# A change to a kernel

A Trainium2 kernel in raw Bass. Each change is traced through the code before it is run; then its result is given, and at the end why.

## The inputs

From the reference program:

~~~python
D_MODEL = 1024
BATCH = 1
SEQ = 128
DEPTH = 1
DEC_BATCH = 1
DEC_SEQ = 512
PAST_LEN = 128
GRID_W = 64
EPS = 1e-6
MLA_HEADS = 8
MLA_NOPE = 64
MLA_ROPE = 32
MLA_V = 64
Q_LORA = 256
KV_LORA = 128
ROPE_BASE = 10000.0
ATTN_BLOCK = 128
RET_HEADS = 4
RET_DK = 128
RET_DV = 128
RET_CHUNK = 64
MIX_A = MLA_HEADS * MLA_V
MIX_B = RET_HEADS * RET_DV
IN_SIZES = (Q_LORA, KV_LORA, MLA_ROPE, RET_HEADS * RET_DK, RET_HEADS * RET_DK, MIX_B, MIX_B, D_MODEL, D_MODEL)
D_IN = Q_LORA + KV_LORA + MLA_ROPE + 2 * RET_HEADS * RET_DK + 2 * MIX_B + 2 * D_MODEL
PEER_HEADS = 8
PEER_DQ = 256
N_KEYS = 128
N_EXPERTS = N_KEYS * N_KEYS
PEER_TOPK = 16
PEER_BLOCK = 128
kernel_name = 'hybrid_mla_retention_peer_diffusion_step'
~~~

The reference program's inputs, by name, type and shape:

~~~text
x_prompt: float32 [1, 128, 1024]
x_sample: float32 [1, 512, 1024]
c: float32 [1, 1024]
cache_ckv: float32 [1, 1, 128, 128]
cache_krope: float32 [1, 1, 128, 32]
state_ret_fwd: float32 [1, 1, 4, 128, 128]
state_ret_bwd: float32 [1, 1, 4, 128, 128]
c_ctx: float32 [1024]
w_mod: float32 [1, 1024, 6144]
b_mod: float32 [1, 6144]
norm_mix: float32 [1, 1024]
norm_ffn: float32 [1, 1024]
norm_final: float32 [1024]
w_in: float32 [1, 1024, 4512]
q_norm: float32 [1, 256]
kv_norm: float32 [1, 128]
w_uq: float32 [1, 256, 768]
w_ukv: float32 [1, 128, 1024]
ret_logit_fwd: float32 [1, 4]
ret_logit_bwd: float32 [1, 4]
ret_gn: float32 [1, 512]
w_up_a: float32 [1, 512, 1024]
w_up_b: float32 [1, 512, 1024]
w_o: float32 [1, 1024, 1024]
peer_wq: float32 [1, 1024, 2048]
peer_keys1: float32 [1, 8, 128, 128]
peer_keys2: float32 [1, 8, 128, 128]
peer_u: float32 [1, 16384, 1024]
peer_v: float32 [1, 16384, 1024]
~~~

## The kernel

This version passes the check below. Parts that the changes do not touch are left out, as marked.

~~~python
from contextlib import ExitStack
import numpy as np
import concourse.bass as bass
from concourse import mybir
F32 = mybir.dt.float32
U32 = mybir.dt.uint32
F16 = mybir.dt.float16
BF16 = mybir.dt.bfloat16
ACT = mybir.ActivationFunctionType
ALU = mybir.AluOpType
AX = mybir.AxisListType
P = 128
# ... lines 13 to 15 left out
N = NCTX + NLAT
NT = N // P
# ... lines 18 to 21 left out
HEADS, NOPE, ROPE, VD = 8, 64, 32, 64
QK = NOPE + ROPE
ATT_SCALE = QK ** -0.5
RH, DK = 4, 128
# ... lines 26 to 32 left out
M_CQ, M_CKV, M_KR, M_RQ, M_RK, M_RV, M_RG, M_GATE, M_END = 0, 2, 3, 4, 8, 12, 16, 20, 36
# ... lines 34 to 38 left out
GATE_UP = 2.0 ** 14
# ... lines 40 to 60 left out
    def __init__(self, eng, sem, n=0):
        self.eng, self.sem, self.n = eng, sem, n
# ... lines 63 to 66 left out
def build(nc, a, outs):
    y_prompt, y_sample, new_ckv, new_kr, new_sf, new_sb = outs
    gates_d = nc.dram_tensor("gates_scratch", (16, P, N), F32, kind="Internal").ap()
    scores_d = nc.dram_tensor("scores_scratch", (NT, P, 16 * NK), F32, kind="Internal").ap()
    x2_d = nc.dram_tensor("x2_scratch", (NT, P, D), F32, kind="Internal").ap()
    act_d = nc.dram_tensor("act_scratch", (NK, P, NLAT), F32, kind="Internal").ap()
    wgt_d = nc.dram_tensor("wgt_scratch", (P, NLAT // WB, NK * WB), F32, kind="Internal").ap()
    with ExitStack() as top:
# ... lines 75 to 89 left out
        Q_UP, Q_U = M_END // 4, M_END // 4 + KC
        def two_power(link, total, tmp, inv, scale):
            link(nc.vector.tensor_scalar(tmp.bitcast(U32), total.bitcast(U32), 1, 0x3F800000,
                                         ALU.logical_shift_right, ALU.bitwise_and))
            link(nc.vector.tensor_scalar(inv, tmp, 2.0 ** 50, 2.0 ** -70, ALU.mult, ALU.max))
            return nc.vector.reciprocal(scale, inv)
# ... lines 96 to 100 left out
        class Linear:
            def __init__(self, ctx, tag, w_dram):
                self.tag, self.w, self.ps, self.total_ps = tag, w_dram, None, None
# ... lines 104 to 115 left out
            def sem(self, what, b):
                return s(f"{self.tag}_{what}{b}")
            @staticmethod
            def scales(q):
                return {Q_UP: (1, 2), Q_UP + 1: (1, 2), Q_UP + 2: (3,), Q_UP + 3: (3,)}.get(q, (0,)) if isinstance(q, int) else (0,)
            def inverses(self, q):
                return sum(len(self.scales(i)) for i in range(q)) if isinstance(q, int) else q + 2
            def load(self, sp, q, b):
                sp.wait_ge(self.sem("split", b), q)
                sp.dma_start(self.raw[b][:, :, :].rearrange("p k m -> p (k m)"),
                             self.w[bass.ds(4 * q + b, 1)].rearrange("o p m -> p (o m)")
                             ).then_inc(self.sem("loaded", b), 16)
            def square(self, act, q, b):
                act.wait_ge(self.sem("loaded", b), 16 * q + 16)
                act.wait_ge(self.sem("total", b // 2), q)
                act.wait_ge(self.sem("square", (b + 3) % 4), q + (b > 0))
                nc.scalar.activation(self.junk[:], self.raw[b][:], ACT.Square, accum_out=self.ssq[:, b:b + 1]
                                     ).then_inc(self.sem("square", b), 1)
            def total(self, pe, q, g):
                pe.wait_ge(self.sem("square", 2 * g), q + 1)
                pe.wait_ge(self.sem("square", 2 * g + 1), q + 1)
                pe.wait_ge(self.sem("scaled", 1 - g), q + g)
                nc.tensor.matmul(self.total_ps[:, 2 * g:2 * g + 2], ones[:], self.ssq[:, 2 * g:2 * g + 2],
                                 start=True, stop=True).then_inc(self.sem("total", g), 1)
            def scale(self, dve, q, g):
                c = slice(2 * g, 2 * g + 2)
                dve.wait_ge(self.sem("total", g), q + 1)
                for b in (2 * g, 2 * g + 1):
                    dve.wait_ge(self.sem("split", b), q)
                    dve.wait_ge(self.sem("inverse", b), self.inverses(q))
                link = Chain(dve, self.sem("chain", g), 2 * q)
                two_power(link, self.total_ps[:, c], self.tmp[:, c], self.inv[:, c], self.wsc[:, c]
                          ).then_inc(self.sem("scaled", g), 1)
            def inverse(self, dve, q, b):
                dve.wait_ge(self.sem("scaled", b // 2), q + 1)
# ... lines 151 to 154 left out
            def inverse_act(self, act, q, b):
                act.wait_ge(self.sem("scaled", b // 2), q + 1)
                nc.scalar.activation(self.out_inv[:, 0, b:b + 1], self.inv[:, b:b + 1], ACT.Copy, scale=hinv[:, 0:1]
                                     ).then_inc(self.sem("inverse", b), 1)
            def head(self, act, q, b):
                act.wait_ge(self.sem("scaled", b // 2), q + 1)
                act.wait_ge(self.sem("product", b), q)
                nc.scalar.activation(self.hi[b][:], self.raw[b][:], ACT.Copy, scale=self.wsc[:, b:b + 1]
                                     ).then_inc(self.sem("head", b), 1)
            def rest(self, dve, q, b):
                dve.wait_ge(self.sem("scaled", b // 2), q + 1)
                dve.wait_ge(self.sem("head", b), q + 1)
                nc.vector.scalar_tensor_tensor(out=self.lo[b][:], in0=self.raw[b][:], scalar=self.wsc[:, b:b + 1],
                                               in1=self.hi[b][:], op0=ALU.mult, op1=ALU.subtract
                                               ).then_inc(self.sem("split", b), 1)
# ... lines 170 to 203 left out
            def act_slab(self, act, q, b, left=2):
                if (to := self.ahead(q, b, 3, left)):
                    self.head(act, *to)
                if (to := self.ahead(q, b, 5, left)):
                    self.square(act, *to)
            def dve_before(self, dve, q, b, left=2, inverse=True):
                if b % 2 and (to := self.ahead(q, b, 3, left)):
                    self.scale(dve, to[0], to[1] // 2)
                if inverse and (to := self.ahead(q, b, 1, left)):
                    self.inverse(dve, *to)
            def dve_after(self, dve, q, b, left=2):
                if (to := self.ahead(q, b, 3, left)):
                    self.rest(dve, *to)
# ... lines 217 to 219 left out
            def pe_before(self, pe, q, b, left=2):
                if b % 2 and (to := self.ahead(q, b, 3, left)):
                    self.total(pe, to[0], to[1] // 2)
# ... lines 223 to 225 left out
        class Second:
            def __init__(self, ctx):
# ... lines 228 to 249 left out
                self.sum, self.tmp, self.inv, self.scale = (sb(ctx, f"vp_{n}", [P, 2, 2]) for n in ("sum", "tmp", "inv", "scale"))
                self.yinv = sb(ctx, "vp_yinv", [P, 2])
                self.total_ps = None
# ... lines 253 to 259 left out
            def load(self, sp, i, gp):
                sp.wait_ge(s(f"vp_v_split{gp}"), VG * i)
                sp.dma_start(self.v_raw[gp][:, :, :].rearrange("p c d -> p (c d)"),
                             a["v"][:, bass.ds((2 * i + gp) * VG * D, VG * D)]).then_inc(s(f"vp_ld_v{gp}"), 16)
                sp.wait_ge(s(f"vp_a_split{gp}"), VG * i)
                sp.dma_start(self.w_raw[gp][:, :, :], wgt_d[:, :, bass.ds((2 * i + gp) * VG * WB, VG * WB)]
                             ).then_inc(s(f"vp_ld_w{gp}"), 16)
                sp.dma_start(self.g_act[gp][:, :, :], act_d[bass.ds((2 * i + gp) * VG, VG)].rearrange("c p n -> p c n")
                             ).then_inc(s(f"vp_ld_a{gp}"), 16)
# ... lines 269 to 283 left out
            def heads_v(self, act, i, gp):
                act.wait_ge(s(f"vp_scaled{gp}"), i + 1)
                for c_ in range(VG):
                    nc.scalar.activation(self.v_hi[gp][:, c_, :], self.v_raw[gp][:, c_, :], ACT.Copy,
                                         scale=self.scale[:, gp, 0:1]).then_inc(s(f"vp_v_head{gp}"), 1)
            def heads_a(self, act, i, gp):
                act.wait_ge(s(f"vp_scaled{gp}"), i + 1)
                for c_ in range(VG):
                    nc.scalar.activation(self.a_hi[gp][:, c_, :], self.g_act[gp][:, c_, :], ACT.Copy,
                                         scale=self.scale[:, gp, 1:2]).then_inc(s(f"vp_a_head{gp}"), 1)
# ... lines 294 to 303 left out
            def total(self, pe, i, gp):
                pe.wait_ge(s(f"vp_sq{gp}"), 2 * i + 2)
                pe.wait_ge(s(f"vp_scaled{gp}"), i)
                nc.tensor.matmul(self.total_ps[:, gp, :], ones[:], self.sum[:, gp, :], start=True, stop=True
                                 ).then_inc(s(f"vp_total{gp}"), 1)
            def scales(self, dve, i, gp):
                link = Chain(dve, s(f"vp_chain{gp}"), 2 * i)
                dve.wait_ge(s(f"vp_total{gp}"), i + 1)
                two_power(link, self.total_ps[:, gp, :], self.tmp[:, gp, :], self.inv[:, gp, :], self.scale[:, gp, :]
# ... lines 313 to 316 left out
            def split_v(self, dve, i, gp, c_):
                dve.wait_ge(s(f"vp_v_head{gp}"), VG * i + c_ + 1)
                nc.vector.scalar_tensor_tensor(out=self.v_lo[gp][:, c_, :], in0=self.v_raw[gp][:, c_, :],
                                               scalar=self.scale[:, gp, 0:1], in1=self.v_hi[gp][:, c_, :],
                                               op0=ALU.mult, op1=ALU.subtract).then_inc(s(f"vp_v_split{gp}"), 1)
            def split_a(self, dve, i, gp, c_):
                dve.wait_ge(s(f"vp_a_head{gp}"), VG * i + c_ + 1)
                nc.vector.scalar_tensor_tensor(out=self.a_lo[gp][:, c_, :], in0=self.g_act[gp][:, c_, :],
                                               scalar=self.scale[:, gp, 1:2], in1=self.a_hi[gp][:, c_, :],
# ... lines 326 to 342 left out
        lin = Linear(hidden, "lin", a["w_all"])
        C_MIX, C_FFN, C_QN, C_KVN, C_GN, C_LOG = 0, 8, 16, 18, 19, 23
        with ExitStack() as mixer:
# ... lines 346 to 362 left out
            def norm_dve(dve, link, tag, ps, wrk, c_norm, m_shift, m_scale, k, total):
# ... lines 364 to 378 left out
                act_scale(dve, link, k, total, tag + "_scaled")
                split_dve(dve, tag, k)
            def total_pe(pe, tag, total, k, n):
                pe.wait_ge(s(tag + "_hsq"), n)
                nc.tensor.matmul(total, ones[:], hsum[:, k, 0:n], start=True, stop=True).then_inc(s(tag + "_total"), 1)
            def split_act(act, tag, k):
                act.wait_ge(s(tag + "_scaled"), 1)
                for kc in range(KC):
                    nc.scalar.activation(h_hi[:, kc, :], act_buf[:, kc, :], ACT.Copy, scale=hscale[:, k:k + 1]
# ... lines 388 to 404 left out
            with ExitStack() as keep:
# ... lines 406 to 416 left out
                with ExitStack() as c1:
# ... lines 418 to 442 left out
                    lin.ps, lin.total_ps = banks, ps_tot[:, :]
                    nq, gq = M_END // 4, M_GATE // 4
                    total = ps_n[:, 0, 400:400 + KC]
# ... lines 446 to 459 left out
                    def _(sp):
# ... lines 461 to 463 left out
                        for i in range(NMW):
# ... lines 465 to 469 left out
                            if i == 7:
                                for b in range(4):
                                    lin.load(sp, 0, b)
                        for b in range(3):
                            lin.load(sp, 1, b)
# ... lines 475 to 479 left out
                        def step(q):
                            for b in range(4):
                                lin.load(sp, q, b)
                        lin.load(sp, 1, 3)
# ... lines 484 to 488 left out
                    def _(act):
# ... lines 490 to 497 left out
                        for b in (0, 1):
                            lin.square(act, 0, b)
                        for b in (0, 1):
                            lin.head(act, 0, b)
                        for b in (2, 3):
                            lin.square(act, 0, b)
                        lin.head(act, 0, 2)
                        norm_act(act, "n1", 0)
                        lin.square(act, 1, 0)
# ... lines 507 to 540 left out
                        def slab(q, b, left):
                            lin.act_slab(act, q, b, left)
                            if q >= gq:
# ... lines 544 to 547 left out
                                nc.scalar.activation(halves(gate[b]), lin.out(b), ACT.Sigmoid,
                                                     scale=lin.out_inv[:, 0, b:b + 1]
# ... lines 550 to 555 left out
                    def _(dve):
                        link = Chain(dve, s("dve1"))
                        nc.vector.memset(csil, 0.0).then_inc(s("csil0"), 1)
                        for i in range(NMW):
# ... lines 560 to 567 left out
                            if i in (10, 13):
                                lin.scale(dve, 0, (i - 10) // 3)
                            if i in (11, 12, 14):
                                lin.rest(dve, 0, min(i - 11, 2))
# ... lines 572 to 576 left out
                        norm_dve(dve, link, "n1", None, None, C_MIX, 0, KC, 0, total)
# ... lines 578 to 680 left out
                    def _(pe):
# ... lines 682 to 690 left out
                        for i in range(NMW):
# ... lines 692 to 704 left out
                            if i in (10, 11):
                                lin.total(pe, 0, i - 10)
                        gather(NMW - 1)
                        total_pe(pe, "n1", total, 0, KC)
# ... lines 709 to 779 left out
                with ExitStack() as c2:
                    W = NLAT + 384
                    CTX, UNITS = 2, 2 + HEADS
# ... lines 783 to 787 left out
                    st_out = flat_p[:, 2 * N:2 * N + 2 * RH * DK].rearrange("p (g h d) -> p g h d", g=2, h=RH)
                    dmat = [b[:, :, :].rearrange("p k m -> p (k m)")[:, 0:W] for b in lin.raw]
                    steps = [lin.junk[:, :, :].rearrange("p k m -> p (k m)").bitcast(F32), sb(c2, "steps1", [P, NLAT])]
                    ksteps = sb(c2, "ksteps", [P, 2 * RH])
                    state = sb(c2, "state", [P, 2, RH, DK])
                    inv_e = ckv[:, 512:512 + P]
                    rv_tok = sb(c2, "rv_tok", [P, NT, 512])
# ... lines 795 to 806 left out
                    halfmax = flat_p[:, W:W + 8 * UNITS].rearrange("p (u k) -> p u k", k=8)
                    rowmax = flat_p[:, W + 8 * UNITS:W + 12 * UNITS].rearrange("p (u k) -> p u k", k=4)
# ... lines 809 to 811 left out
                    pr = pb(c2, "pr", [P, 512])
                    rs = pb(c2, "rs", [P, 512])
                    ry = pb(c2, "ry", [P, 512])
                    PIECES = RH * NT
                    def max_at(u, part=0):
                        return u if u < CTX else CTX + 8 * (u - CTX) + part
                    def key_at(u, k=0):
                        return u if u < CTX else CTX + 5 * (u - CTX) + k
                    def done(u):
                        return key_at(u + 1)
                    def ctx_heads(u):
                        return [u + 2 * i for i in range(4)]
                    def slots(body):
                        for u in range(CTX, UNITS):
                            for k in range(5):
                                body(u, k, 5 * (u - CTX - 1) + k)
                    def out_of(h_x, p):
# ... lines 829 to 834 stand in the diff
                        for dst, name in ((steps[0], "steps0"), (steps[1][:], "steps1"), (ksteps[:], "ksteps"), (state[:], "state"),
                                          (inv_e, "inv_k"), (rel[0], "rel0"), (msk[0], "msk0"),
                                          (rel[1], "rel1"), (msk[1], "msk1")):
                            sp.dma_start(dst, a[name]).then_inc(s("ret_ld"), 16)
# ... lines 839 to 844 stand in the diff
                        def negate(u):
                            act.wait_ge(s("rows"), u + 1)
                            if u < CTX:
                                dst = q_h[QK:QK + 1, u:HEADS:2, 0:NCTX]
                                src = pr[QK:QK + 1, :].rearrange("p (i n) -> p i n", i=4)
                            else:
                                dst, src = q_h[QK:QK + 1, u - CTX, NCTX:N], pr[QK:QK + 1, :]
                            nc.scalar.activation(dst, src, ACT.Copy, scale=-1.0).then_inc(s("qrow"), 1)
                        def exponent(u, k=0):
                            i = key_at(u, k)
                            act.wait_ge(s("s_mm"), i + 1)
                            if i >= 4:
                                act.wait_ge(s("a_mm"), i - 3)
                            nc.scalar.activation(p_t[i % 4][:], pa[i % 2][:], ACT.Exp, scale=ATT_SCALE
                                                 ).then_inc(s("exp"), 1)
                        def take(u):
                            p, g = u // 2, u % 2
                            act.wait_ge(s("a_mm"), done(u))
# ... lines 863 to 870 left out
                        def decays(h):
                            for g in (0, 1):
                                if h:
                                    act.wait_ge(s("dmat"), h)
                                nc.scalar.activation(dec[g], rel[g], ACT.Exp, scale=lg[:, RH * g + h:RH * g + h + 1]
                                                     ).then_inc(s("dec"), 1)
                        def query_decays(h):
                            for g in (0, 1):
                                if h:
                                    act.wait_ge(s("ret_st"), h)
                                nc.scalar.activation(qdec[g][:], steps[g][:, :], ACT.Exp,
                                                     scale=lg[:, RH * g + h:RH * g + h + 1]).then_inc(s("qexp"), 1)
                        for h in range(RH):
                            nc.scalar.activation(proj[:, M_RG + h, :], proj[:, M_RG + h, :], ACT.Silu).then_inc(s("silu_g"), 1)
                        act.wait_ge(s("lg_abs"), 1)
                        nc.scalar.activation(lgw[:, 1, :], lgw[:, 0, :], ACT.Exp, scale=-1.0).then_inc(s("lg_exp"), 1)
# ... lines 887 to 897 left out
                        def body(u, k, i):
# ... lines 899 to 904 left out
                            if k == 2 and u + 1 < UNITS:
                                negate(u + 1)
                            if u == CTX and k < 3:
                                decays(k + 1)
                            if i % NT == NT - 2 and i < PIECES - 2:
                                query_decays((i + 2) // NT)
                            h = u - CTX - 3
                            if k == 4 and 0 <= h < RH:
                                act.wait_ge(s("centred"), h + 1)
                                nc.scalar.activation(t, y_t[:, h, :], ACT.Square).then_inc(s("gn_sq"), 1)
                            h = u - CTX - 4
                            if k == 1 and 0 <= h < RH:
                                act.wait_ge(s(f"gn{h}_var"), 1)
                                nc.scalar.activation(root, var, ACT.Abs_reciprocal_sqrt).then_inc(s(f"gn{h}_root"), 1)
                            if k == 3 and 0 <= h < RH:
                                act.wait_ge(s("ret_out"), h + 1)
                                nc.scalar.activation(h_lo[:, RH + h, :].bitcast(BF16), y_t[:, h, :], ACT.Square,
# ... lines 922 to 929 stand in the diff
                                                 ).then_inc(s("ret_hi"), 1)
                        high(UNITS // 2 - 1)
                    @block.vector
                    def _(dve):
                        link = Chain(dve, s("dve2"))
                        V = nc.vector
                        x = cols[:, C_LOG:C_LOG + 8]
                        def maximum(u, part=0):
                            i = max_at(u, part)
                            dve.wait_ge(s("m_mm"), i + 1)
                            if u < CTX:
                                V.tensor_reduce(rowmax[:, u, :], pm[i % 2][:, :].rearrange("p (i n) -> p i n", i=4),
                                                AX.X, ALU.max).then_inc(s("m_read"), 1)
                            else:
# ... lines 944 to 961 left out
                        def turned(k):
                            dve.wait_ge(s("turned3"), k + 1)
                            dst = rv_tok[:, k, :] if k < NT else rk_tok
# ... lines 965 to 975 left out
                        def mask(i):
                            h, j = i // NT, i % NT
# ... lines 978 to 980 left out
                            if i >= 2:
                                dve.wait_ge(s("ret_av"), i - 1)
                            n, c0 = (NCTX, 384) if j == 0 else (NLAT, 384 - P * (j - 1))
                            V.scalar_tensor_tensor(out=scm[i % 2][:, 0:n], in0=rs[:, 0:n], scalar=RET_SCALE,
                                                   in1=dmat[h][:, c0:c0 + n], op0=ALU.mult, op1=ALU.mult
                                                   ).then_inc(s("ret_masked"), 1)
# ... lines 987 to 999 left out
                        act_scale(dve, link, 1, pr[:, 400:400 + NALL // P], "att_scaled")
# ... lines 1001 to 1019 left out
                        dve.wait_ge(s("turned3_read"), NT + 1)
                        dve.wait_ge(s("kst_exp"), 1)
                        for g in (0, 1):
                            for h in range(RH):
                                cs = slice(h * DK, h * DK + DK)
                                V.tensor_scalar(kdec[g][:, cs], rk_tok[:, cs], ksteps[:, RH * g + h:RH * g + h + 1],
                                                RET_SCALE, ALU.mult, ALU.mult).then_inc(s("kdec"), 1)
                        for g in (0, 1):
                            for h in range(RH):
                                k = g * RH + h
# ... lines 1030 to 1032 left out
                        def body(u, k, i):
                            h = u - CTX - 4
                            if k == 1 and 0 <= h < RH:
# ... lines 1036 to 1040 left out
                            if u + 2 < UNITS and k < 4:
# ... lines 1042 to 1045 left out
                            if 0 <= i < PIECES:
                                mask(i)
                            if i % NT == 1 and 0 < i < PIECES:
                                dve.wait_ge(s("ret_av"), i)
                                V.tensor_copy(y_t[:, i // NT, 0:NCTX], ry[:, 0:NCTX]).then_inc(s("y_ctx"), 1)
                            if i % NT == 0 and 0 < i <= PIECES:
                                dve.wait_ge(s("ret_av"), i)
                                V.tensor_copy(y_t[:, i // NT - 1, NCTX:N], ry[:, :]).then_inc(s("y_lat"), 1)
                            if u == CTX and k < 3:
                                decay_matrix(k + 1)
                            if i % NT == NT - 1 and i < PIECES - 1:
                                query_decays((i + 1) // NT)
# ... lines 1058 to 1066 left out
                            if k == 2 and 0 <= h < RH:
                                dve.wait_ge(s(f"gn{h}_root"), 1)
                                link(V.tensor_tensor(t, root, root, ALU.mult))
                                link(V.tensor_tensor(t, t, var, ALU.mult))
                                link(V.tensor_scalar(t, t, -0.5, 1.5, ALU.mult, ALU.add))
                                link(V.tensor_tensor(r, root, t, ALU.mult))
                                link(V.scalar_tensor_tensor(out=y_t[:, h, :], in0=y_t[:, h, :],
                                                            scalar=cols[:, C_GN + h:C_GN + h + 1],
                                                            in1=r, op0=ALU.mult, op1=ALU.mult))
                                dve.wait_ge(s("silu_g"), h + 1)
                                V.tensor_tensor(y_t[:, h, :], y_t[:, h, :], proj[:, M_RG + h, :], ALU.mult
                                                ).then_inc(s("ret_out"), 1)
                            h = u - CTX - 3
                            if k == 4 and 0 <= h < RH:
                                dve.wait_ge(s("gn_mean"), h + 1)
                                dve.wait_ge(s("y_lat"), h + 1)
                                dve.wait_ge(s("y_ctx"), h + 1)
                                for half in (0, 1):
                                    cs = slice(half * NH2, half * NH2 + NH2)
                                    ins = V.tensor_tensor(y_t[:, h, cs], y_t[:, h, cs], pm[half][:, 0:NH2], ALU.subtract)
                                ins.then_inc(s("centred"), 1)
# ... lines 1088 to 1093 stand in the diff
                        act_scale(dve, link, 2, pr[:, 400:400 + RH], "ret_scaled")
                        for h in range(RH):
                            dve.wait_ge(s("ret_hi"), h + 1)
                            V.scalar_tensor_tensor(out=h_lo[:, RH + h, :], in0=y_t[:, h, :], scalar=hscale[:, 2:3],
# ... lines 1098 to 1103 stand in the diff
                            i = max_at(u, part)
                            if i >= 2:
                                pe.wait_ge(s("m_read"), i - 1)
                            if u < CTX:
                                for j, h in enumerate(ctx_heads(u)):
                                    last = nc.tensor.matmul(pm[i % 2][:, j * P:j * P + P], q_h[0:QK, h, 0:NCTX],
                                                            k_h[0:QK, h, 0:NCTX], start=True, stop=True)
                            else:
                                h, q0, k0 = u - CTX, NCTX + (part // 2) * P, NCTX + (part % 2) * NH2
                                last = nc.tensor.matmul(pm[i % 2][:, 0:NH2], q_h[0:QK, h, q0:q0 + P], k_h[0:QK, h, k0:k0 + NH2],
                                                        start=True, stop=True)
                            last.then_inc(s("m_mm"), 1)
                        def rows(u):
                            if u < CTX:
                                pe.wait_ge(s("m_read"), u + 1)
                            else:
                                pe.wait_ge(s("maxed"), u - CTX + 1)
                            if u:
                                pe.wait_ge(s("qrow"), u)
                            if u == CTX:
                                pe.wait_ge(s("att_scaled"), 1)
                            for j in range(4):
                                last = nc.tensor.matmul(pr[QK:QK + 1, j * P:j * P + P], rowmax[:, u, j:j + 1], ident[:],
                                                        start=True, stop=True, tile_position=(0, QK))
                            last.then_inc(s("rows"), 1)
                        def score(u, k=0):
                            i = key_at(u, k)
                            if i >= 2:
                                pe.wait_ge(s("exp"), i - 1)
                            if k == 0:
                                pe.wait_ge(s("qrow"), u + 1)
# ... lines 1135 to 1143 left out
                        def attend(u, k=0):
                            i = key_at(u, k)
# ... lines 1146 to 1155 left out
                            last.then_inc(s("a_mm"), 1)
                        def turn(k):
                            if k >= 2:
                                pe.wait_ge(s("turned3_read"), k - 1)
                            for h in range(RH):
                                src = proj[:, M_RV + h, k * P:k * P + P] if k < NT else proj[:, M_RK + h, 0:P]
                                last = nc.tensor.transpose((rs, ry)[k % 2][:, h * P:h * P + P], src, ident[:])
                            last.then_inc(s("turned3"), 1)
                        def ret_score(i):
                            h, j = i // NT, i % NT
                            if i:
                                pe.wait_ge(s("ret_masked"), i)
# ... lines 1168 to 1170 left out
                        def ret_values(i):
                            h, j = i // NT, i % NT
                            pe.wait_ge(s("ret_masked"), i + 1)
                            v = rv_tok[:, j, h * DK:h * DK + DK]
                            if j == 0:
                                if h:
                                    pe.wait_ge(s("y_lat"), h)
                                nc.tensor.matmul(ry[:, 0:NCTX], v, scm[i % 2][:, 0:NCTX], start=True, stop=True
                                                 ).then_inc(s("ret_av"), 1)
                                return
                            if j == 1:
# ... lines 1182 to 1185 left out
                                ins.then_inc(s("ret_st"), 1)
                            last = nc.tensor.matmul(ry[:, :], v, scm[i % 2][:, :], start=False, stop=(j == NT - 1))
                            last.then_inc(s("ret_av"), 1)
# ... lines 1189 to 1207 left out
                        pe.wait_ge(s("qrow"), 2)
                        nc.tensor.matmul(pr[:, 400:400 + NALL // P], ones[:], hsum[:, 1, 0:NALL // P], start=True, stop=True
# ... lines 1210 to 1217 left out
                        pe.wait_ge(s("turned3_read"), NT + 1)
                        pe.wait_ge(s("kdec"), 2 * RH)
                        for k in range(2 * RH):
                            g, h = k // RH, k % RH
# ... lines 1222 to 1227 left out
                        def body(u, k, i):
# ... lines 1229 to 1235 left out
                            if k == 0 and 0 <= h < RH:
                                pe.wait_ge(s("centred"), h + 1)
                            if k == 1 and 0 <= h < RH:
                                pe.wait_ge(s("gn_sq"), h + 1)
                                pe.wait_ge(s("m_read"), max_at(u + 2, 2) if u + 2 < UNITS else max_at(UNITS))
                                mean_of(t, "gn_var")
                                pe.wait_ge(s(f"gn{h}_var"), 1)
                            if u + 2 < UNITS and k < 4:
                                maximum(u + 2, 2 * k)
                                maximum(u + 2, 2 * k + 1)
                            if k == 2 and u + 1 < UNITS:
                                rows(u + 1)
                            if 0 <= i < PIECES:
                                if i == 0:
                                    pe.wait_ge(s("st_read"), 2 * RH)
                                ret_score(i)
                            if 0 < i <= PIECES:
                                ret_values(i - 1)
                            h = u - CTX - 3
                            if k == 4 and 0 <= h < RH:
                                pe.wait_ge(s("y_lat"), h + 1)
                                pe.wait_ge(s("y_ctx"), h + 1)
                                pe.wait_ge(s("m_read"), max_at(min(u + 2, UNITS - 1), 7) + 1)
# ... lines 1259 to 1264 stand in the diff
                banks = [pb(c4, f"mrg_ps{b}", [P, 2, 512]) for b in (0, 1)]
                spare = pb(c4, "mrg_spare", [P, 4, 512])
                lin.ps, lin.total_ps = banks, spare[:, 0, 0:4]
                q_t = sb(c4, "q_t", [P, 16, N])
                gates = [[q_t[:, KC * g + m, :] for m in range(KC)] for g in (0, 1)]
                wrk = [sb(c4, f"n2_{n}", [P, N]) for n in ("var", "root", "r", "t")]
                gm = sb(c4, "gm", [P, 4, 2])
                x2_tok = [sb(c4, f"x2_tok{b}", [P, D]) for b in (0, 1)]
                keys_t = sb(c4, "keys_t", [P, 16, NK])
                sc_tok = [sb(c4, f"sc_tok{b}", [P, 16 * NK]) for b in (0, 1)]
                total = banks[1][:, 0, 0:KC]
                UP, WO, WQ, LAST = 0, KC, 2 * KC, 4 * KC
                block = c4.enter_context(nc.Block())
                def slabs_in(slab):
                    for sl in range(LAST):
# ... lines 1280 to 1287 stand in the diff
                        lin.load(sp, Q_UP + 1 + m // 4, m % 4)
                        if m == 3:
                            sp.dma_start(x_t[:], a["x_t"]).then_inc(s("ld_x4"), 16)
                        if m == 5:
                            sp.dma_start(keys_t[:], a["keys_t"]).then_inc(s("ld_keys"), 16)
                    for sl in range(4 + KC, LAST + 4):
                        lin.load(sp, Q_UP + sl // 4, sl % 4)
                    for tt in range(NT):
                        sp.wait_ge(s("sc_read"), 4 * tt + 4)
                        sp.dma_start(scores_d[tt], sc_tok[tt % 2][:]).then_inc(s(f"sc_st{tt % 2}"), 16)
                    sp.wait_ge(s("sc_st0"), 48)
                    sp.wait_ge(s("sc_st1"), 32)
                    sp.wait_ge(s("x2_st0"), 48)
# ... lines 1301 to 1313 stand in the diff
                            act.wait_ge(s(f"x2_st{(k // 2) % 2}"), 16 * (k // 4))
                        act.wait_ge(s("x2_turned"), k + 1)
                        nc.scalar.activation(x2_tok[(k // 2) % 2][:, 512 * (k % 2):512 * (k % 2) + 512],
                                             spare[:, 1 + k % 3, :], ACT.Copy).then_inc(s("x2_read"), 1)
                        if k % 2:
                            act.wait_ge(s("x2_read"), k + 1)
                            act.dma_start(x2_d[k // 2], x2_tok[(k // 2) % 2][:]).then_inc(s(f"x2_st{(k // 2) % 2}"), 16)
                    def h_square(tag, k, kc, junk):
                        nc.scalar.activation(junk, act_buf[:, kc, :], ACT.Square,
                                             accum_out=hsum[:, k, kc:kc + 1]).then_inc(s(tag + "_hsq"), 1)
                    def slab(sl, q, b, left):
                        if UP < sl <= WO:
                            m = sl - 1
                            act.wait_ge(lin.sem("evac", m % 4), Q_UP + 1 + m // 4)
                            h_square("m", 3, m, wrk[m // 2].bitcast(BF16)[:, m % 2 * N:m % 2 * N + N])
                            if m == KC - 1:
                                split_act(act, "m", 3)
                        if WO < sl <= WQ:
                            m = sl - 1
                            act.wait_ge(lin.sem("evac", m % 4), Q_UP + 1 + m // 4)
                            act.wait_ge(s("m_split"), KC)
                            nc.scalar.activation(act_buf[:, m - WO, :], x_t[:, m - WO, :], ACT.Square).then_inc(s("n2_sq"), 1)
                        if sl == WQ:
                            root_act(act, "n2", wrk)
                            for k in range(3):
                                x2_copy(k)
                            for kc in range(KC):
                                act.wait_ge(s("n2_h"), 2 * kc + 2)
                                h_square("n2", 0, kc, h_lo[:, kc, :].bitcast(BF16))
                                if kc + 3 < 2 * NT:
                                    x2_copy(kc + 3)
                            split_act(act, "n2", 0)
                        lin.act_slab(act, q, b, left)
                    slabs_in(slab)
# ... lines 1348 to 1358 stand in the diff
                        if sl == WO:
                            dve.wait_ge(s("m_total"), 1)
                            act_scale(dve, link, 3, total, "m_scaled")
                            split_dve(dve, "m", 3)
                            lin.inverse(dve, q, b)
                        if sl == WQ:
                            norm_dve(dve, link, "n2", spare[:, 2:4, :], wrk, C_FFN, 3 * KC, 4 * KC, 0, total)
                            lin.inverse(dve, q, b)
                        if WO + 2 < sl < WQ:
                            k = sl - WO - 2
                            dve.wait_ge(s("n2_sq"), k + 1)
                            if k > 1:
                                dve.wait_ge(s("n2_sum"), k - 1)
                            nc.vector.tensor_tensor(act_buf[:, 0, :], act_buf[:, 0, :], act_buf[:, k, :], ALU.add
# ... lines 1373 to 1375 left out
                        if sl < WO:
                            for g, what in enumerate(("first", "product")):
                                dve.wait_ge(lin.sem(what, b), q + 1 - (Q_UP if g == 0 else 0))
# ... lines 1379 to 1397 left out
                            nc.vector.tensor_scalar(gm[:, b, g:g + 1], mod[:, m + 2 * KC:m + 2 * KC + 1, g],
                                                    lin.out_inv[:, 0, b:b + 1], None, ALU.mult).then_inc(s(f"gm{b}"), 1)
                        dve.wait_ge(s(f"gm{b}"), 2 * ((sl - WO) // 4) + 2)
                        ps = lin.ps[b % 2]
                        for g, bank, c0, c1_, x0 in ((0, 0, 0, NCTX, 0), (1, 0, NCTX, NH2, NCTX), (1, 1, 0, NH2, NH2)):
                            ins = nc.vector.scalar_tensor_tensor(
                                out=x_t[:, m, x0:x0 + c1_ - c0], in0=ps[:, bank, c0:c1_], scalar=gm[:, b, g:g + 1],
                                in1=x_t[:, m, x0:x0 + c1_ - c0], op0=ALU.mult, op1=ALU.add)
                        ins.then_inc(lin.sem("evac", b), 1)
                    slabs_in(slab)
                    for k in range(4 * NT):
                        if k >= 8:
                            dve.wait_ge(s(f"sc_st{(k // 4) % 2}"), 16 * (k // 8))
                        dve.wait_ge(s("sc_mm"), k + 1)
                        nc.vector.tensor_copy(sc_tok[(k // 4) % 2][:, 512 * (k % 4):512 * (k % 4) + 512],
# ... lines 1413 to 1420 stand in the diff
                        for k in (0, KC - 2, KC - 1):
                            for half in (0, 1):
                                last = nc.tensor.matmul(spare[:, 2 + half, 0:NH2], ones[:], act_buf[:, k, half * NH2:half * NH2 + NH2],
                                                        start=(k == 0), stop=(k == KC - 1))
                        last.then_inc(s("n2_meansq"), 1)
                    def turn(k):
                        if k >= 3:
                            pe.wait_ge(s("x2_read"), k - 2)
                        if k == 1:
                            pe.wait_ge(s("n2_var"), 1)
                        for j in range(4):
                            last = nc.tensor.transpose(spare[:, 1 + k % 3, j * P:j * P + P],
                                                       x_t[:, 4 * (k % 2) + j, (k // 2) * P:(k // 2) * P + P], ident[:])
                        last.then_inc(s("x2_turned"), 1)
                    def slab(sl, q, b, left):
                        staged = None
                        if sl == WO:
                            total_pe(pe, "m", total, 3, KC)
                            staged = "m_split"
                        if sl == WQ:
                            mean_square()
                            for k in range(2 * NT):
                                turn(k)
                            total_pe(pe, "n2", total, 0, KC)
# ... lines 1445 to 1454 left out
                    for k in range(4 * NT):
# ... lines 1456 to 1475 left out
        with ExitStack() as c5:
# ... lines 1477 to 1518 left out
            second.total_ps = ps_h[:, 0, 0:4].rearrange("p (g n) -> p g n", g=2)
            lin.ps, lin.total_ps = banks, ps_tot[:, :]
# ... lines 1521 to 1538 left out
            def _(sp):
# ... lines 1540 to 1542 left out
                def quad(q):
                    for b in range(4):
                        lin.load(sp, q, b)
# ... lines 1546 to 1553 left out
                def tile(t, more):
                    for m in range(SEG):
                        lin.load(sp, *at(t, m))
# ... lines 1557 to 1565 left out
                second.load(sp, 0, 0)
                sp.wait_ge(s("routed"), ROUTE_OPS * NT)
                sp.wait_ge(s("picked"), 2 * NT)
# ... lines 1569 to 1572 left out
                second.load(sp, 0, 1)
            @block.scalar
            def _(act):
                def column(q, b, left=2):
# ... lines 1577 to 1581 left out
                    nc.scalar.activation(ga[b][:], lin.ps[b % 2][:, 0, :], ACT.Gelu_apprx_tanh,
                                         scale=lin.out_inv[:, 0, b:b + 1]).then_inc(lin.sem("evac", b), 1)
# ... lines 1584 to 1589 left out
                lin.square(act, Q_U + 1, 0)
# ... lines 1591 to 1599 left out
                def evict(t, k):
# ... lines 1601 to 1603 left out
                    for half in (0, 1):
                        n0 = (k % (NBATCH // 2)) * OB + half * QB
                        act.wait_ge(s(f"gates_mm{half}"), NBATCH * t + k + 1)
                        nc.scalar.activation(stage[blk][:, :, n0:n0 + QB],
                                             ps_w[half][:, :, :].rearrange("p n k -> p k n"), ACT.Copy,
                                             scale=1.0 / GATE_UP).then_inc(s(f"gates_read{half}"), 1)
# ... lines 1610 to 1640 left out
                nc.scalar.activation(coef0, dots[:], ACT.Gelu_apprx_tanh, scale=hinv[:, 0:1]).then_inc(s("dots_act"), 1)
# ... lines 1642 to 1834 left out
            def _(pe):
# ... lines 1836 to 1871 left out
                def last_slab(q, b, left):
                    lin.pe_slab(pe, q, b, left)
                    if (left, b) == (0, 1):
                        second.total(pe, 0, 0)
                rolled(pe, Q_U + NK // 4, last_slab, Q_U + (NK - TAIL) // 4)
        s.clear("vp_")
        with ExitStack() as c:
            second.split_home()
            acc = sb(c, "acc", [P, NT, D])
# ... lines 1881 to 1885 left out
            st = sb(c, "st", [P, 5, NT])
# ... lines 1887 to 1889 left out
            second.total_ps = pb(c, "ps_tot", [P, 2, 2])
# ... lines 1891 to 1900 left out
            def _(sp):
                for b in range(4):
                    sp.wait_ge(s(f"vp_act_st{b}"), 16 * (NK // 4))
                def step(i):
                    for gp in (0, 1):
                        second.load(sp, i, gp)
                step(1)
                sp.dma_start(nf[:], a["norm_final"]).then_inc(s("ld7"), 16)
                for k in range(NT):
                    sp.dma_start(x2[k][:, :], x2_d[k]).then_inc(s("ld7"), 16)
                run(sp, 2, npass, step)
                for k in range(NT):
# ... lines 1913 to 1915 left out
                sp.wait_ge(s("st_y"), 16 * NT)
            @block.scalar
            def _(act):
# ... lines 1919 to 1933 left out
                for k in range(2 * KC):
                    nc.scalar.activation(diag[:, k, :], ident[:], ACT.Copy,
                                         scale=mod[:, 5 * KC + k % KC, k // KC:k // KC + 1]).then_inc(s("diag"), 1)
# ... lines 1937 to 1941 left out
                for k in range(NT):
# ... lines 1943 to 1948 left out
                root(act, NT - 1)
            @block.vector
            def _(dve):
# ... lines 1952 to 2016 left out
                def residual(k):
                    if k == 0:
                        dve.wait_ge(s("row_add"), PICKS)
                        dve.wait_ge(s("g2"), 4)
                        dve.wait_ge(s("ld7"), 16 * (NT + 1))
# ... lines 2022 to 2046 left out
                for k in range(1, NT):
# ... lines 2048 to 2053 left out
                finish(NT - 2)
                variance(NT - 1)
                finish(NT - 1)
            @block.tensor
            def _(pe):
                def products(i, gp, j=None, ngp=None):
# ... lines 2060 to 2062 left out
                    for r in range(R):
# ... lines 2064 to 2074 left out
                        if r == 2 and ngp is not None:
                            second.total(pe, j, ngp)
# ... lines 2077 to 2085 left out
                def step(i, more=True, first=False):
                    if first:
                        second.total(pe, i, 1)
# ... lines 2089 to 2144 left out
def constants():
# ... lines 2146 to 2153 left out
    return {
# ... lines 2155 to 2160 left out
        "ksteps": np.concatenate([np.repeat(P - 1 - p, RH, 1), np.repeat(p, RH, 1)], 1),
# ... lines 2162 to 2164 left out
OUTS = [("y_prompt", (NCTX, D)), ("y_sample", (NLAT, D)), ("new_ckv", (NCTX, 128)), ("new_kr", (NCTX, ROPE)),
        ("new_sf", (DK, RH, DK)), ("new_sb", (DK, RH, DK))]
# ... lines 2167 to 2178 left out
~~~

## The check

Each version is built for the chip and then run in the instruction-level simulator with its race detector on. The run must end, and the outputs must be finite and agree with the reference within bounds. A version can fail by a data race, a semaphore race, a deadlock, NaN or inf, wrong values, a read of memory that it has not written, or a refusal by the build. The simulator fills memory that was never written with NaN and refuses most reads of bytes that still belong to an earlier tile.

## Change 1, to the kernel above

~~~diff
--- before.py
+++ after.py
@@ -829,6 +829,7 @@
                         return h_x[:, 0:4, 0:NCTX] if p == 0 else h_x[:, p - 1, NCTX:N]
                     def pair_of(buf, p):
                         return buf[:, :].rearrange("p (i n) -> p i n", i=4) if p == 0 else buf[:, :]
+                    lin.total_ps = pr[:, 408:412]
                     block = c2.enter_context(nc.Block())
                     @block.sync
                     def _(sp):
@@ -839,6 +840,9 @@
                         sp.wait_ge(s("st_read"), 2 * RH)
                         for g, dst in ((0, new_sf), (1, new_sb)):
                             sp.dma_start(dst, st_out[:, g, :, :]).then_inc(s("st_state"), 16)
+                        for b in range(4):
+                            sp.wait_ge(s("ret_masked"), NT * b + NT)
+                            lin.load(sp, Q_UP, b)
                         sp.wait_ge(s("st_state"), 32)
                     @block.scalar
                     def _(act):
@@ -922,8 +926,14 @@
                                                      accum_out=hsum[:, 2, h:h + 1]).then_inc(s("ret_hsq"), 1)
                             if k == 4 and u % 2 == 0:
                                 high(u // 2 - 1)
+                            if u == UNITS - 2 and k < 4:
+                                lin.square(act, Q_UP, k)
                         slots(body)
                         take(UNITS - 1)
+                        act.wait_ge(s("ret_av"), PIECES)
+                        act.wait_ge(s("ret_st"), RH)
+                        for b in range(3):
+                            lin.head(act, Q_UP, b)
                         act.wait_ge(s("ret_scaled"), 1)
                         for h in range(RH):
                             nc.scalar.activation(h_hi[:, RH + h, :], y_t[:, h, :], ACT.Copy, scale=hscale[:, 2:3]
@@ -1088,6 +1098,8 @@
                         slots(body)
                         last = UNITS // 2 - 1
                         invert(last, 0)
+                        lin.scale(dve, Q_UP, 0)
+                        lin.scale(dve, Q_UP, 1)
                         invert(last, 1)
                         normalise(last)
                         dve.wait_ge(s("ret_total"), 1)
@@ -1098,6 +1110,9 @@
                                                    in1=h_hi[:, RH + h, :], op0=ALU.mult, op1=ALU.subtract
                                                    ).then_inc(s("ret_lo"), 1)
                         low(last)
+                        dve.wait_ge(s("a_mm"), key_at(UNITS))
+                        for b in range(3):
+                            lin.rest(dve, Q_UP, b)
                     @block.tensor
                     def _(pe):
                         def maximum(u, part=0):
@@ -1259,6 +1274,8 @@
                                 mean_of(y_t[:, h, :], "gn_mean")
                         slots(body)
                         pe.wait_ge(s("qrow"), UNITS)
+                        lin.total(pe, Q_UP, 0)
+                        lin.total(pe, Q_UP, 1)
                         total_pe(pe, "ret", pr[:, 400:400 + RH], 2, RH)
             s.clear("lin")
             with ExitStack() as c4:
@@ -1280,8 +1297,6 @@
                         slab(sl, Q_UP + sl // 4, sl % 4, 1 if sl >= LAST - 4 else 2)
                 @block.sync
                 def _(sp):
-                    for b in range(4):
-                        lin.load(sp, Q_UP, b)
                     for m in range(KC):
                         for g in (0, 1):
                             sp.dma_start(gates[g][m], gates_d[m + KC * g]).then_inc(s(f"gate_ld{m}{g}"), 16)
@@ -1301,13 +1316,6 @@
                     sp.wait_ge(s("x2_st1"), 32)
                 @block.scalar
                 def _(act):
-                    for b in (0, 1):
-                        lin.square(act, Q_UP, b)
-                    for b in (0, 1):
-                        lin.head(act, Q_UP, b)
-                    for b in (2, 3):
-                        lin.square(act, Q_UP, b)
-                    lin.head(act, Q_UP, 2)
                     lin.square(act, Q_UP + 1, 0)
                     def x2_copy(k):
                         if k >= 4:
@@ -1348,11 +1356,6 @@
                 @block.vector
                 def _(dve):
                     link = Chain(dve, s("dve4"))
-                    lin.scale(dve, Q_UP, 0)
-                    for b in (0, 1):
-                        lin.rest(dve, Q_UP, b)
-                    lin.scale(dve, Q_UP, 1)
-                    lin.rest(dve, Q_UP, 2)
                     lin.inverse(dve, Q_UP, 0)
                     def slab(sl, q, b, left):
                         m = sl % KC
@@ -1413,8 +1416,6 @@
                                               spare[:, k % 4, :]).then_inc(s("sc_read"), 1)
                 @block.tensor
                 def _(pe):
-                    lin.total(pe, Q_UP, 0)
-                    lin.total(pe, Q_UP, 1)
                     def mean_square():
                         pe.wait_ge(s("n2_sq"), KC)
                         pe.wait_ge(s("n2_sum"), KC - 3)
~~~

### Trace

1. The diff, hunk by hunk.
 - c2 setup: `lin.total_ps = pr[:, 408:412]`, four fp32 columns of the single bank `pr`.
 - c2 sync: four `lin.load(sp, Q_UP, b)` into `lin.raw[b]`, each after `ret_masked >= NT * b + NT`.
 - c2 scalar: squares for b = 0..3 in slots k = 0..3 of u = `UNITS - 2` (write `lin.junk`, `ssq`). After the slots, waits on `ret_av` and `ret_st`, then heads 0..2 into `lin.hi`.
 - c2 vector: `lin.scale` for groups 0 and 1 between the two `invert` calls; rests 0..2 into `lin.lo` at the end, after `a_mm`.
 - c2 tensor: `lin.total` 0 and 1 after `qrow >= UNITS`, before `total_pe(pe, "ret", ...)`.
 - c4 sync, scalar, vector, tensor: the same calls for Q_UP are removed.

2. Constants. NCTX = 128 and NLAT = 512 give N = 640, NT = 5, PIECES = 20. UNITS = 10, CTX = 2, and Q_UP = 36 // 4 = 9.

3. Does `s.clear("lin")` between c2 and c4 wipe the moved counts? The old c4 began with `sp.wait_ge(self.sem("split", b), q)` for q = 9, counts made in c1. Likewise `s.clear("vp_")` is followed by a wait on `vp_act_st{b}` for counts already made. The argument therefore names the prefix that survives, and the lin counts carry across.

4. Loads over `dmat`. `dmat` is a view of `lin.raw`, 896 of each buffer's columns. `mask(i)` reads `dmat[h]` with h = i // 5 and increments `ret_masked`. Load 0 waits for 5 (pieces 0..4), load 1 for 10, load 3 for 20. `decay_matrix` writes each matrix before its masks, so load b follows every printed use of `dmat[b]`. Piece 19 has 5 * (u - 3) + k = 19, that is u = 6, k = 4, well before the squares at u = 8.

5. Squares over `junk`. `steps[0]` is `lin.junk` viewed as F32, and ACT reads it in `query_decays(h)`. The last call has i = 13: u = 5, k = 3, h = 3. Square 0 comes at u = 8, k = 0. ACT has waited for `centred >= 3` at u = 7, k = 4, and DVE makes that increment after its own `query_decays(3)` at i = 14, whose body is left out. Among the squares, each waits for its predecessor: square 1 wants `lin_square0 >= 10`, square 0 wants `lin_square3 >= 9`. The first is made by the square just before it, the second stands from c1.

6. Can the new waits form a cycle? PE reaches `lin.total` after all its slots; `qrow` reaches 10 when ACT runs `negate(9)` at u = 8, k = 2. Total 0 needs squares 0 and 1 at 10, done by ACT at u = 8. Total 1 needs squares 2 and 3 plus `scaled0 >= 10`, which DVE gives right after `invert(last, 0)`. Then scale 1 runs, ACT heads have both `scaled` counts, and DVE's `ret_scaled` follows `ret_total`. ACT gives `ret_hi` after its heads, and DVE runs rests last. Heads want `product >= 9`, scale wants `split >= 9` and 9 inverses, all from c1. The printed edges close no cycle; the body of `invert` is left out.

7. Aliases of `lin.hi` and `lin.lo` in c2 are in left-out lines. The added waits on `ret_av >= 20`, `ret_st >= 4` and `a_mm >= key_at(10)` come after the PE uses they name. Nothing printed contradicts them.

8. c4 after removal. Slab 0 calls `act_slab` with distance 3, which yields head (9, 3), the one not moved, and `dve_after` the matching rest. `lin.square(act, Q_UP + 1, 0)` and `lin.inverse(dve, Q_UP, 0)` remain. Load (10, b) waits for `split >= 10`, given for b = 0..2 by the rests in c2 and for b = 3 by slab 0. Total (10, 0) wants `scaled1 >= 10`, already there. No wait loses its producer.

9. PSUM: older users of `pr`. `rows(u)` writes row 96, columns 0..511, across 408..411. `negate(u)` reads it and increments `qrow`; `qrow >= 10` before total 0 covers all of them. The attention total's read ends before `rows(2)`, through `att_scaled`. The matmul writes fp32 columns from SBUF operands, which is legal, and writes them before any read.

10. PSUM: total 1 against scale 0. Both are in bank `pr`, columns 410:412 and 408:410. `pe.wait_ge(self.sem("scaled", 1 - g), q + g)` makes total 1 wait for `scaled0 >= 10`. That closes this pair.

11. PSUM: scale 1 against the ret total. DVE waits for `lin_total1 >= 10`, then the first instruction of `two_power` reads `total_ps[:, c]`, which is `pr[:, 410:412]`, all partitions. On PE the instruction after total 1 is `total_pe(pe, "ret", pr[:, 400:400 + RH], 2, RH)`, which writes `pr[:, 400:404]`, again all partitions, same bank. What must it wait for? Only `pe.wait_ge(s("ret_hsq"), 4)`.

12. When is `ret_hsq` 4? The square that increments it is at k = 3 with h = u - 6 = 3, so u = 9, inside ACT's slots. It needs `ret_out >= 4`, given by DVE at u = 9, k = 2, before DVE's slots end and so before scale 1. No path leads from DVE's scale 1 read to that increment, and none leads from `scaled1` to the ret matmul. In the other direction DVE waits on `ret_total` only after both scales, so nothing delays the read past the matmul either. Both become ready when total 1 ends: a TensorE write and a VectorE read of one bank in the same quadrants, unordered.

13. Do disjoint columns save it? The Trainium skill's PSUM page says no: a TensorE write with a VectorE read of one bank × quadrant raises `PSUM_COLLISION` even at disjoint columns, and the hardware does not arbitrate. The old c4 placed this total in `spare[:, 0, 0:4]`, while the ret total sat in `pr` in c2, so the two never shared a bank. After the move `pr` has a second reader that `total_pe` does not know about.

14. Weighing. Loads, squares, counters and the c4 remainder show no fault on printed lines; the hidden aliases stay unjudged. The one printed fault is the ret total matmul against the read in scale 1 on bank `pr`. The pair is unordered on every schedule and falls right after total 1, with PE and DVE released together. The values would likely be right in bytes, since the columns differ, so the forecast is a bank conflict reported as a data race. The remaining doubt is whether the detector reports it when the columns are disjoint.

Verdict before the run: it fails with a data race (chance of passing: 24 in 100).

### Result

The version failed with a data race.

~~~text
PsumBankConflict: PSUM bank conflict (core 0): DVE READ(pr) and the earlier PE WRITE(pr) both use PSUM bank 5, partitions 0-31, and nothing orders them: the earlier instruction is PE instruction #2301 and engine DVE is only synchronized with PE instructions through #2300.
Prior Instruction I-5060 :  PE Matmult wait:S[ret_hsq]>=4 out=[dt.float32@pr_set+400:[[512, 128], [1, 4]]] in=[dt.float32@hsum_set+16:[[32, 128], [1, 4]], dt.float32@ones_set:[[128, 128], [1, 128]]] start_tensor_calc=True stop_tensor_calc=True tile_size=(128, 128) tile_position=(0, 0)  update:S[ret_total]++1
Current Instruction I-4427 : DVE TensorScalarPtr wait:S[lin_inverse3]>=9 out=[dt.uint32@lin_tmp_set+2:[[4, 128], [1, 2]]] in=[dt.uint32@pr_set+410:[[512, 128], [1, 2]], 1, 1065353216] op0=AluOpType.logical_shift_right reverse0=False op1=AluOpType.bitwise_and reverse1=False apply_transpose=False is_tensor_scalar_addr=False is_scalar_tensor_tensor=False is_tensor_tensor_scan=False negate_second_output=False  update:S[lin_chain1]++1
~~~

## Trying a fix

Steps 11 to 13 found this fault. PE #2301 is I-5060, the ret total writing `pr` from 400 after only `ret_hsq` >= 4; DVE's I-4427 is scale 1 reading `pr` from 410. DVE is ordered only after #2300. The matmul must wait for that read.

~~~diff
--- before.py
+++ after.py
@@ -1277,4 +1277,5 @@
                         lin.total(pe, Q_UP, 0)
                         lin.total(pe, Q_UP, 1)
+                        pe.wait_ge(lin.sem("scaled", 1), Q_UP + 1)
                         total_pe(pe, "ret", pr[:, 400:400 + RH], 2, RH)
             s.clear("lin")
~~~

`scaled1` reaches 10 at the end of scale 1, after its read of `pr`, so the ret matmul now follows that read. DVE waits for `ret_total` only after both scales, so the printed waits form no cycle. Total 1 already waits for scale 0. The risk is a second fault behind this one: the moved heads and rests write buffers whose aliases in c2 are in left-out lines. That leaves a moderate doubt. Chance of passing: 73 in 100.

The patched version passed the check.

The passing run confirms that ordering the ret total after scale 1 clears the conflict and that the added wait does not deadlock; the version was not run on a chip. The patch cures the fault and keeps the whole change. It gives up only the overlap of that matmul with scale 1. The forecast's doubt about aliases rested on left-out lines, as it says; no race appeared there.

## Why change 1 failed

The rule is on the Trainium skill's PSUM page: a TensorE write and a VectorE read of one bank × quadrant must be ordered, even at disjoint columns. Before the change these lines were safe because the weight totals stood in `spare` in c4, and the ret total in `pr` in c2, in another block.

A chip can be harmed: the page measured that pair as an error, with colliding reads mostly returning wrong data. This kernel on a chip: not run.

The trace in hindsight. The trace's forecast of a data race was right, and steps 11 to 13 decided it.

Step 13 is false in "a second reader": `negate` and two `act_scale` calls already read `pr`. Step 14 is false for a chip in "values would likely be right": the PSUM page says colliding reads mostly return wrong data, disjoint columns included.

The doubt about disjoint columns is settled: the detector reports them. Steps 3 (how `s.clear` names), 6 (`invert`), 7 (aliases of `hi` and `lo`) and 8 (`ahead`) rested on left-out lines. The patched version keeps the loads, heads and rests, and the scales after `invert(last, 0)`, and it passed, so in the simulator those left-out lines brought no deadlock and no race; the printed code alone does not show why.

To carry over. When a matmul result moves into spare columns of a PSUM bank already in use, list every engine access to that bank × quadrant and find the semaphore that orders each pair across engines; disjoint columns do not count as order.
